# A change to a kernel

A Trainium2 kernel in raw Bass. Each change is traced through the code before it is run; then its result is given, and at the end why.

## The inputs

From the reference program:

~~~python
D_MODEL = 1024
BATCH = 1
SEQ = 256
DEPTH = 2
WINDOWS = (128, 512, 2048)
DILATIONS = (1, 4, 16)
N_GROUPS = 3
HEADS_PER_GROUP = 8
HEAD_DIM = 128
N_ATTN_HEADS = N_GROUPS * HEADS_PER_GROUP
ATTN_OUT_WIDTH = HEADS_PER_GROUP * HEAD_DIM
QKV_WIDTH = N_GROUPS * 3 * HEADS_PER_GROUP * HEAD_DIM
NUM_BUCKETS = 32
MAX_DISTANCE = 2048
LRU_WIDTH = D_MODEL
LRU_BLOCKS = 4
LRU_BLOCK_WIDTH = LRU_WIDTH // LRU_BLOCKS
LRU_CONV_WIDTH = 4
LRU_C = 8.0
D_FF = 3 * D_MODEL
FFN_CONV_WIDTH = 3
RMS_EPS = 1e-6
NEG_INF = -1e30
N_ATTN_LAYERS = (DEPTH + 1) // 2
N_LRU_LAYERS = DEPTH // 2
DEPTH_2 = 1
CTX_LEN = 256
GRID_W = 64
N_HEADS_GDN = 4
N_HEADS_RET = 4
W_GDN = N_HEADS_GDN * HEAD_DIM
W_RET = N_HEADS_RET * HEAD_DIM
MIX_WIDTH = W_GDN + W_RET
IN_COLS = 4 * W_GDN + 4 * N_HEADS_GDN + 4 * W_RET
CONV_K = 5
CHUNK = 64
D_FF_2 = ((8 * D_MODEL + 3 * 256 - 1) // (3 * 256)) * 256
ROPE_THETA = 10000.0
ROPE_SEQ_PAIRS = 16
ROPE_ROW_PAIRS = 24
ROPE_COL_PAIRS = 24
NORM_EPS = 1e-6
def setup_inputs(seed=0):
    out = dict(first_inputs(seed))
    for name, value in second_inputs(seed + 1).items():
        if name != "x":
            out[name + "_2"] = value
    return out
def setup_inputs(seed=0):
    import zlib
    import numpy as np
    out = dict(_drawn_inputs(seed))
    spreads = {}
    factors = {'lru_ga_b': 8.0,
     'lru_gx_b': 8.0,
     'ada_b_2': 3.05,
     'norm_mix_g_2': 3.425,
     'norm_ffn_g_2': 3.069,
     'gdn_a_log_2': 3.271,
     'gdn_norm_g_2': 8.0,
     'ret_norm_g_2': 6.952}
    for name, (base, spread) in spreads.items():
        noise = np.random.default_rng([zlib.crc32(name.encode()), seed]).standard_normal(out[name].shape)
        drawn = base * np.exp(spread * noise) if base else spread * noise
        out[name] = jnp.asarray(drawn.astype(out[name].dtype))
    for name, factor in factors.items():
        out[name] = (out[name] * factor).astype(out[name].dtype)
    return out
~~~

## The kernel

This version passes the check below. Parts that the changes do not touch are left out, as marked.

~~~python
from contextlib import ExitStack
import numpy as np
import concourse.bass as bass
from concourse import mybir
F32 = mybir.dt.float32
F32R = mybir.dt.float32r
ALU = mybir.AluOpType
ACT = mybir.ActivationFunctionType
AX = mybir.AxisListType
P = 128
D = 1024
KT = D // P
TT = 2
S = TT * P
EPS = 1e-6
NS = 3
SLOT = 4096
HD_SCALE = float(P) ** -0.5
GROUPS = 3
HEADS = 8
# ... lines 21 to 33 left out
BLK = 16
NB = P // BLK
NPARTS, PARTS_AT = 3, 13312
# ... lines 37 to 71 left out
STREAM = stream_order()
NCH = len(STREAM)
POSITION = {c: i for i, c in enumerate(STREAM)}
def build_program(nc, A, out):
    ctx = ExitStack()
    with ctx:
        def sb(name, shape):
            return ctx.enter_context(nc.sbuf_tensor(name, shape, F32))
        sems = {}
        def S_(name):
            if name not in sems:
                sems[name] = ctx.enter_context(nc.semaphore(name))
            return sems[name]
        ring = sb("ring", [P, NS, SLOT])
        x = sb("x", [P, TT, D])
        gains = sb("gains", [P, 2, D])
        gates = sb("gates", [P, 2, D])
# ... lines 89 to 92 left out
        modT = sb("modT", [P, 48, 2])
# ... lines 94 to 96 left out
        arena_space = nc.sbuf_tensor("arena", [P, 31744], F32)
        arena = arena_space.__enter__()
# ... lines 99 to 104 stand in the diff
        block_inverses = nc.dram_tensor("block_inverses", [NB, TT2 * H4, 2, BLK, BLK], F32)
        ident = cst[:, C_ID, :]
        def region(start, *shape):
            n = int(np.prod(shape))
            assert start + n <= 31744, (start, shape)
            v = arena[:, start:start + n]
            if len(shape) == 1:
                return v
            names = "abcd"[:len(shape)]
            return v.rearrange(f"p ({' '.join(names)}) -> p {' '.join(names)}",
                               **{k: m for k, m in zip(names, shape)})
        def pcol(name, i=0, n=1):
            return par[:, PC[name] + i:PC[name] + i + n]
        xn = region(0, TT, D)
        hT = region(2048, KT, S)
        bias = region(4096, HEADS, GROUPS, S)
        V = region(10240, TT, GROUPS, 4, P)
# ... lines 122 to 135 left out
        ti = region(10240, KT, S)
        av = region(12288, KT, S)
# ... lines 138 to 144 stand in the diff
            i = POSITION[chunk]
            pe.wait_ge(S_(f"landed{i % NS}"), 16 * (i // NS + 1))
            return ring[:, i % NS, :]
# ... lines 148 to 154 stand in the diff
                for t in range(TT):
                    self.ready(act, t)
                    nc.scalar.activation(xn[:, t, :], self.src[:, t, :], ACT.Square,
                                         accum_out=small[:, self.col + t:self.col + t + 1]).then_inc(S_("norm_squared"), 1)
            def pool(self, pool):
                rstd(pool, "norm", self.index, self.col)
            def vector_scale(self, dve):
                for t in range(TT):
                    dve.wait_ge(S_("norm_rstd"), TT * self.index + t + 1)
                    nc.vector.tensor_scalar(self.scaled[:, t, :], self.src[:, t, :],
                                            smallp[:, self.col + t:self.col + t + 1], None, ALU.mult).then_inc(S_("norm_scaled"), 1)
            def tensor(self, pe):
                for t in range(TT):
                    pe.wait_ge(S_("norm_scaled"), TT * self.index + t + 1)
                    for k in range(KT):
                        o = ps[:, self.banks[k // 2], (k % 2) * S + t * P:(k % 2) * S + (t + 1) * P]
# ... lines 171 to 177 stand in the diff
                    eng.wait_ge(S_("norm_transposed"), KT // 2 * self.index + k // 2 + 1)
                    src = ps[:, self.banks[k // 2], (k % 2) * S:(k % 2 + 1) * S]
                    done = S_(("norm_out_scalar", "norm_out_vector")[which])
                    if which == 0:
                        b = self.shift(k) if self.shift else 0.0
                        nc.scalar.activation(self.dst[:, k, :], src, ACT.Identity, scale=self.gain(k), bias=b).then_inc(done, 1)
                    elif self.shift:
                        nc.vector.tensor_scalar(self.dst[:, k, :], src, self.gain(k), self.shift(k), ALU.mult, ALU.add).then_inc(done, 1)
                    else:
                        nc.vector.tensor_scalar(self.dst[:, k, :], src, self.gain(k), None, ALU.mult).then_inc(done, 1)
            def done(self, eng):
                eng.wait_ge(S_("norm_out_scalar"), KT // 2 * (self.index + 1))
                eng.wait_ge(S_("norm_out_vector"), KT // 2 * (self.index + 1))
        def rstd(pool, name, index, col):
            for t in range(TT):
                pool.wait_ge(S_(name + "_squared"), TT * index + t + 1)
                c = slice(col + t, col + t + 1)
                nc.gpsimd.tensor_scalar(smallp[:, 32 + col + t:33 + col + t], small[:, c], 1.0 / D, EPS, ALU.mult, ALU.add).then_inc(S_("pool_step"), 1)
                pool_steps[0] += 1
# ... lines 197 to 227 stand in the diff
                    pe.wait_ge(S_("low_parts"), n + 1)
                    frees = kk % 4 == 3 or kk == self.tiles - 1
                    for t in range(TT):
                        for x_part, w_part in ((1, 0), (0, 0), (0, 1)):
                            for half in range(2):
                                w0 = half * 512
                                last = nc.tensor.matmul(ps[:, 2 * t + half, :], parts[:, n % NPARTS, x_part, D + t * P:D + (t + 1) * P],
                                                        parts[:, n % NPARTS, w_part, w0:w0 + 512],
                                                        start=kk == 0 and x_part == 1, stop=kk == self.tiles - 1 and w_part == 1)
                                if frees:
                                    last.then_inc(S_("chunk_used"), 1)
                                    frees = False
                    last.then_inc(S_("parts_used"), 1)
            def done(self, eng):
                eng.wait_ge(S_("parts_used"), self.first + self.tiles)
        class Residual:
            def __init__(self, index, col, gain, product, normed=True, gain_ready=None):
                self.index, self.col, self.gain, self.normed, self.gain_ready = index, col, gain, normed, gain_ready
                self.product = product
            def y_ready(self, eng, t):
                if isinstance(self.product, SplitProjection):
                    self.product.done(eng)
                elif t == 0:
                    eng.wait_ge(S_("out_y"), 1)
# ... lines 252 to 255 left out
            def scalar(self, act):
                if not self.normed:
                    return
                for t in range(TT):
                    self.y_ready(act, t)
                    nc.scalar.activation(xn[:, t, :].rearrange("p (a b) -> p a b", a=2), self.y(t), ACT.Square,
                                         accum_out=small[:, self.col + t:self.col + t + 1]).then_inc(S_("out_squared"), 1)
# ... lines 263 to 265 left out
            def vector(self, dve):
                self.gain_ready(dve)
                g = self.gain.rearrange("p (a b) -> p a b", a=2)
                for t in range(TT):
                    tmp = xn[:, t, :].rearrange("p (a b) -> p a b", a=2)
                    if self.normed:
                        dve.wait_ge(S_("out_rstd"), TT * self.index + t + 1)
                        nc.vector.scalar_tensor_tensor(tmp, self.y(t), smallp[:, self.col + t:self.col + t + 1], g, ALU.mult, ALU.mult).then_inc(S_("out_gained"), 1)
# ... lines 274 to 276 left out
                    dve.wait_ge(S_("out_gained"), TT * self.index + t + 1)
                    nc.vector.tensor_tensor(x[:, t, :], x[:, t, :], xn[:, t, :], ALU.add).then_inc(S_("out_x"), 1)
            def x_ready(self, eng, t):
                eng.wait_ge(S_("out_x"), TT * self.index + t + 1)
# ... lines 281 to 289 stand in the diff
        r_mix1 = Residual(2, 10, gains[:, 0, :], p_mix1, gain_ready=gain_ready(2))
        r_ffn1 = Residual(3, 14, gains[:, 1, :], p_ffn1, gain_ready=gain_ready(3))
# ... lines 292 to 300 stand in the diff
        rope = region(8192, TT2, 2, P)
        lvl = region(9216, 2 * LEVELS + 1, P)
# ... lines 303 to 387 left out
        yT = region(2048, KT, S)
# ... lines 389 to 395 stand in the diff
        block = ctx.enter_context(nc.Block())
        @block.sync
        def _(sp):
            sp.dma_start(x[:, :, :], A["x"].rearrange("(t p) d -> p t d", p=P)).then_inc(S_("x_in"), 16)
            sp.dma_start(cst[:, :, :], A["cst"][:, 0:6, :]).then_inc(S_("cst_in"), 16)
            for s in range(NS):
                sp.dma_start(ring[:, s, :], A["W"][s]).then_inc(S_(f"landed{s}"), 16)
            with sp.Fori(1, NCH // NS) as r:
                for s in range(NS):
                    sp.wait_ge(S_("chunk_used"), NS * (r - 1) + s + 1)
                    sp.dma_start(ring[:, s, :], A["W"][r * NS + s]).then_inc(S_(f"landed{s}"), 16)
            for i in range(NCH // NS * NS, NCH):
                sp.wait_ge(S_("chunk_used"), i - NS + 1)
                sp.dma_start(ring[:, i % NS, :], A["W"][i]).then_inc(S_(f"landed{i % NS}"), 16)
            for t in range(TT):
                sp.wait_ge(S_("final"), t + 1)
                sp.dma_start(out[t * P:(t + 1) * P, :], xn[:, t, :]).then_inc(S_("stored"), 16)
            sp.wait_ge(S_("stored"), 16 * TT)
        @block.gpsimd
        def _(pool):
# ... lines 416 to 448 left out
        def _(act):
# ... lines 450 to 463 left out
            for kind, a, g in ORDER:
                if kind in "VK":
                    for n in range(2):
# ... lines 467 to 471 left out
                        src = ps[:, unit % 3, :]
                        if kind == "V":
                            if a == 1:
                                act.wait_ge(S_("head_out"), 4)
                            dst = V[:, n, g, :, :].rearrange("p a b -> p (a b)")
                        else:
                            if a >= 2:
                                act.wait_ge(S_("scores"), 2 * a - 2)
                            dst = QKb[a % 2][:, g, 2 * n:2 * n + 2, :].rearrange("p a b -> p (a b)")
                        nc_a.activation(dst, src, ACT.Copy).then_inc(S_("proj_out"), 1)
                    if (kind, a, g) == ("V", 0, 2):
                        act.wait_ge(S_("table_out"), 16)
                        for h in range(HEADS):
                            skew = bass.AP(table, P - 1 + h * P * copies, [[copies - 1, P], [WLEN, GROUPS], [1, S]])
                            act.dma_start(bias[:, h, :, :], skew).then_inc(S_("bias_in"), 16)
# ... lines 487 to 492 left out
                elif kind == "T":
                    if a:
                        act.wait_ge(S_("head_out"), a)
                    for n, m in ((0, 4), (1, 4), (2, 1)):
                        act.wait_ge(S_("pT"), 3 * a + n + 1)
                        src = ps[:, 6 + n % 2, 0:m * P].rearrange("p (a b) -> p a b", a=m)
                        nc_a.activation(PT[:, 4 * n:4 * n + m, :], src, ACT.Copy).then_inc(S_("pT_out"), 1)
                else:
                    act.wait_ge(S_("head_out"), a + 1)
                    nc_a.activation(oT[:, a, :].rearrange("p (t q) -> p t q", t=2), ps[:, 7, 0:S].rearrange("p (t q) -> p t q", t=2), ACT.Copy).then_inc(S_("oT"), 1)
            def ada_rows(i):
                chunk_done(act, ("ada", i, 0))
# ... lines 505 to 513 stand in the diff
                        ft = 2 * j + n % 2 + FT * (n // 2)
                        src = ps[:, 4 + 2 * (j % 2) + n // 2, (n % 2) * S:(n % 2 + 1) * S]
                        last = nc_a.activation(u[j % 2][:, n, :], src, ACT.Identity,
                                               scale=pcol("ffn_conv_w", (layer * 3 + 2) * 48 + ft), bias=pcol("ffn_conv_b", layer * 48 + ft))
# ... lines 518 to 533 stand in the diff
                ada_rows(i)
            n_mix1.scalar_square(act)
            n_mix1.evacuate(act, 0)
            act.wait_ge(S_("lru_consts"), 1)
            def lru_taps(i):
                chunk_done(act, ("lin", i, 0))
                for n in range(2):
                    ft = 2 * i + n
                    nc_a.activation(xc[:, ft, :], ps[:, 4 + 2 * (i % 2), n * S:(n + 1) * S], ACT.Identity,
                                    scale=pcol("lru_conv_w", 24 + ft), bias=pcol("lru_conv_b", ft)).then_inc(S_("lru_tap"), 1)
                nc_a.activation(gb[:, 2 * i:2 * i + 2, :].rearrange("p a b -> p (a b)"), ps[:, 5 + 2 * (i % 2), :], ACT.Copy).then_inc(S_("lru_gb"), 1)
            def lru_gates(i):
                act.wait_ge(S_("lgate"), i + 1)
                for n in range(2):
                    ft = 2 * i + n
                    nc_a.activation(tr[:, ft, :], ps[:, 2 * (i % 2), n * S:(n + 1) * S], ACT.Tanh, scale=0.5, bias=small[:, 112 + ft:113 + ft])
                    nc_a.activation(ti[:, ft, :], ps[:, 2 * (i % 2) + 1, n * S:(n + 1) * S], ACT.Tanh, scale=0.5, bias=small[:, 120 + ft:121 + ft]).then_inc(S_("lru_tanh"), 1)
                for n in range(2):
# ... lines 552 to 554 left out
                    nc_a.activation(th[:, ft, :], tr[:, ft, :], ACT.Tanh, scale=small[:, 136 + ft:137 + ft], bias=small[:, 136 + ft:137 + ft]).then_inc(S_("lru_exp"), 1)
# ... lines 556 to 563 left out
            p_mix1.scalar(act)
            r_mix1.scalar(act)
# ... lines 566 to 573 stand in the diff
            act.dma_start(rope[:, :, :, :], A["rope"]).then_inc(S_("rope_in"), 16)
            act.dma_start(lvl[:, :, :], A["cst"][:, 6:, :]).then_inc(S_("lvl_in"), 16)
# ... lines 576 to 584 left out
            def conv_taps(n):
# ... lines 586 to 592 left out
                nc_a.activation(cu[n % 2][:, 0:w], ps[:, n % 8, 0:w], ACT.Identity, scale=hw2[:, 2 * 12 + n:2 * 12 + n + 1]).then_inc(S_("qkv_tap"), 1)
# ... lines 594 to 601 left out
            for n, (what, t) in enumerate(TOKU):
                unit_done(act, n)
                src = ps[:, (12 + n) % 8, :]
                if what in ("z", "rg"):
                    dst = (zt if what == "z" else rgt)[:, t - TT, :]
# ... lines 607 to 620 left out
            for n in range(len(TRANS)):
                what, t = TRANS[n]
                if what in ("rqT", "rkT", "knT", "qnT"):
                    act.wait_ge(S_("trans"), n + 1)
                    dst = {"rqT": rqT, "rkT": rkT, "knT": kT, "qnT": qT}[what]
# ... lines 626 to 661 left out
            for step in range(STEPS):
                for d in DIRS:
                    act.wait_ge(S_("X_turned"), nth(step, d))
                    nc_a.activation(XT[d], B4(4 * d), ACT.Copy).then_inc(S_("XT_in"), 1)
# ... lines 666 to 675 left out
                if step:
                    for d in DIRS:
                        act.wait_ge(S_("wT"), nth(step - 1, d))
                        nc_a.activation(wT[d], B4(4 * d), ACT.Copy, scale=-1.0).then_inc(S_("wT_out"), 1)
                for d in DIRS:
                    act.wait_ge(S_("vnew"), nth(step, d))
                    nc_a.activation(vnew[d], B4(4 * d + 1), ACT.Copy).then_inc(S_("vnew_out"), 1)
            for i, t in enumerate((1, 0)):
                act.wait_ge(S_("o_out"), 7 + i)
                head_squares(0, t)
            for bank, k in ((5, 4), (7, 6), (4, 0)):
# ... lines 687 to 698 stand in the diff
                nc_a.activation(xn[:, t, :], x[:, t, :], ACT.Square, accum_out=small[:, 26 + t:27 + t]).then_inc(S_("last_squared"), 1)
        @block.vector
        def _(dve):
# ... lines 702 to 714 left out
            v.tensor_tensor(wtab[0:HEADS, :, :], ps[0:HEADS, 0:3, 0:WLEN], negm[0:HEADS, :, :], ALU.add).then_inc(S_("table"), 1)
# ... lines 716 to 733 left out
            def ada_out(i):
                dve.wait_ge(S_("ada_t"), i + 1)
                if i // 2 in (2, 5):
                    dve.wait_ge(S_("gate_bias_in"), 32)
                    gg = gates[:, (i // 2) // 3, (i % 2) * 512:(i % 2 + 1) * 512]
                    v.tensor_tensor(gg, gg, ps[:, 7, :], ALU.add).then_inc(S_("ada_out"), 1)
# ... lines 740 to 746 stand in the diff
                        for n in range(4):
                            ft = 2 * j + n % 2 + FT * (n // 2)
                            src = ps[:, 4 + 2 * (j % 2) + n // 2, (n % 2) * S:(n % 2 + 1) * S - sh]
                            dst = u[j % 2][:, n, sh:S]
                            last = v.scalar_tensor_tensor(dst, src, pcol("ffn_conv_w", (layer * 3 + tap) * 48 + ft), dst, ALU.mult, ALU.add)
                        if tap:
                            link(last)
# ... lines 754 to 759 stand in the diff
                link(v.tensor_tensor(w, w, e, ALU.mult))
                link(v.tensor_tensor(w2, w, w, ALU.mult))
                link(v.tensor_scalar(acc, w2, 2.0 / 15, 2.0 / 13, ALU.mult, ALU.add))
                for c in (11, 9, 7, 5, 3, 1):
                    link(v.tensor_tensor(acc, acc, w2, ALU.mult))
                    link(v.tensor_scalar(acc, acc, 2.0 / c, None, ALU.add))
                link(v.tensor_tensor(acc, acc, w, ALU.mult))
            p_mix0.vector(dve)
            r_mix0.vector(dve)
# ... lines 769 to 775 stand in the diff
            link(v.tensor_scalar(tmpc[:, 0:8], lam, -1.0, None, ALU.mult))
            v.tensor_tensor(tmpc[:, 0:8], tmpc[:, 0:8], lam, ALU.min).then_inc(S_("lam_abs"), 1)
            dve.wait_ge(S_("lam_exp"), 1)
            log1p_exp_neg(tmpc[:, 0:8], tmpc[:, 8:16], tmpc[:, 16:24], tmpc[:, 24:32], 8)
            link(v.tensor_scalar(tmpc[:, 0:8], lam, 0.0, None, ALU.min))
# ... lines 781 to 787 stand in the diff
                ada_out(i)
            n_mix1.vector_scale(dve)
            n_mix1.evacuate(dve, 1)
            def lru_conv(i):
                dve.wait_ge(S_("lru_tap"), 2 * i + 2)
                for sh in (1, 2, 3):
                    for n in range(2):
                        ft = 2 * i + n
                        dst = xc[:, ft, sh:S]
                        src = ps[:, 4 + 2 * (i % 2), n * S:(n + 1) * S - sh]
                        last = v.scalar_tensor_tensor(dst, src, pcol("lru_conv_w", (3 - sh) * 8 + ft), dst, ALU.mult, ALU.add)
# ... lines 799 to 816 left out
            for ft in range(KT):
                last = v.tensor_tensor_scan(th[:, ft, :], av[:, ft, :], ti[:, ft, :], 0.0, ALU.mult, ALU.add)
# ... lines 819 to 821 left out
            p_mix1.vector(dve)
            r_mix1.vector(dve)
# ... lines 824 to 831 stand in the diff
            for i in range(9, 12):
                ada_out(i)
            for at, name, blk, which in ((0, "mix_g2", 8, 0), (8, "mix_g2", 8, 1), (16, "ffn_g2", 32, 0)):
                v.scalar_tensor_tensor(modc[:, at:at + 8], modT[:, blk:blk + 8, which:which + 1].rearrange("p a b -> p (a b)"),
                                       1.0, pcol(name, 0, 8), ALU.add, ALU.mult).then_inc(S_("modc"), 1)
            v.tensor_scalar(hw2[:, :], pcol("conv_w2", 0, 60), 0.5, None, ALU.mult).then_inc(S_("half_w"), 1)
            dve.wait_ge(S_("modc"), 3)
# ... lines 839 to 842 left out
            for n in range(12):
# ... lines 844 to 859 left out
                dst = (qT[:, n, :] if n < 4 else kT[:, n - 4, :] if n < 8 else vT[:, n - 8, :])
                v.scalar_tensor_tensor(dst, ct[n % 2][:, 0:w], 1.0, cu[n % 2][:, 0:w], ALU.add, ALU.mult).then_inc(S_("qkv_silu"), 1)
            dve.wait_ge(S_("rope_in"), 16)
            for n, (what, t) in enumerate(TOKU):
                src = ps[:, (12 + n) % 8, :]
                s3 = src.rearrange("p (h d) -> p h d", h=H4)
                if what in ("z", "rg"):
                    dst = (zt if what == "z" else rgt)[:, t - TT, :]
                    dve.wait_ge(S_("tok_act"), TOKA[n] + 1)
                    v.scalar_tensor_tensor(dst, dst, 1.0, src, ALU.add, ALU.mult).then_inc(S_("tok_v"), 1)
                elif what in ("rq", "rk"):
                    unit_done(dve, n)
                    dst = rq[:, t - TT, :, :] if what == "rq" else rk[:, t, :, :]
# ... lines 873 to 900 left out
            for n in range(len(TRANS)):
                what, t = TRANS[n]
                if what in ("v", "kn", "qn"):
# ... lines 904 to 906 left out
                    else:
                        c = 8 + t * 4 if what == "kn" else (t - TT) * 4
                        dst = kn[:, t, :, :] if what == "kn" else qn[:, t - TT, :, :]
# ... lines 910 to 921 left out
            def output_part(kind, step, d, inter, inner):
# ... lines 923 to 925 left out
                done = 4 * (kind == 0) + later(step, d)
# ... lines 927 to 963 left out
            def invert_blocks():
                dve.wait_ge(S_("blocks_in"), 16 * 2 * NB)
                for i in range(1, BLK):
                    for d in DIRS:
                        done = slice(BLK - i, BLK) if d else slice(0, i)
# ... lines 969 to 973 left out
                    for d in DIRS:
                        done = slice(BLK - i, BLK) if d else slice(0, i)
# ... lines 976 to 1096 left out
            for i, t in enumerate((1, 0)):
                dve.wait_ge(S_("head_sq"), 8 + 4 * (i + 1))
                c = 144 + 4 * t
                v.tensor_scalar(small[:, c + 16:c + 20], small[:, c:c + 4], 1.0 / P, EPS, ALU.mult, ALU.add).then_inc(S_("head_var"), 1)
# ... lines 1101 to 1105 left out
                last.then_inc(S_("mixed"), 1)
            dve.wait_ge(S_("yT"), 4)
# ... lines 1108 to 1120 stand in the diff
            for t in range(TT):
                dve.wait_ge(S_("last_rstd"), t + 1)
                v.scalar_tensor_tensor(xn[:, t, :], x[:, t, :], smallp[:, 26 + t:27 + t], gains[:, 0, :], ALU.mult, ALU.mult).then_inc(S_("final"), 1)
        @block.tensor
        def _(pe):
# ... lines 1126 to 1128 left out
            for g in range(GROUPS):
                last = mm(ps[0:HEADS, g, 0:WLEN], relb[0:BUCKETS, HEADS * g:HEADS * (g + 1)], onehot[0:BUCKETS, g, :], True, True)
# ... lines 1131 to 1183 left out
            def out_projection(chunks, src, tiles, order=None, between=None):
                order = order or range(len(chunks))
                for ci in order:
                    chunk = chunks[ci]
                    w = landed(pe, chunk).rearrange("p (k n) -> p k n", k=4)
                    ks = [k for k in range(4) if 4 * ci + k < tiles]
                    for t in range(TT):
                        for n in range(2):
                            for k in ks:
                                kk = 4 * ci + k
# ... lines 1194 to 1197 left out
                    last.then_inc(S_("chunk_used"), 1)
                    if between and ci == order[0]:
                        between()
            def ada(i, first):
# ... lines 1202 to 1207 left out
                last.then_inc(S_("chunk_used"), 1)
                if not first:
                    ada_turn(i - 1)
            def ada_turn(i):
# ... lines 1212 to 1214 left out
                if i // 2 in (2, 5):
                    last = mm(ps[:, 7, :], sel[:, :], row[:, i % 2, :], True, True)
# ... lines 1217 to 1220 left out
            def ada_three(i):
                for n in range(3):
# ... lines 1223 to 1245 stand in the diff
            n_mix1.done(pe)
            def lru_proj(i):
                w = landed(pe, ("lin", i, 0)).rearrange("p (k n) -> p k n", k=KT)
# ... lines 1249 to 1251 left out
                for n in range(4):
                    for k in range(KT):
                        last = mm(ps[:, 4 + 2 * (i % 2) + n // 2, (n % 2) * S:(n % 2 + 1) * S], w[:, k, n * P:(n + 1) * P], hT[:, k, :],
                                  k == 0, k == KT - 1)
                last.then_inc(S_("chunk_used"), 1)
            def lru_gate(i, w):
# ... lines 1258 to 1260 left out
                for which in range(2):
                    for n in range(2):
                        for k in range(2):
                            last = mm(ps[:, 2 * (i % 2) + which, n * S:(n + 1) * S], w[:, which, i, k, n * P:(n + 1) * P], xc[:, 2 * i + k, :],
# ... lines 1265 to 1268 left out
            for i in range(1, 4):
                lru_proj(i)
                lru_gate(i - 1, lgw)
            lru_gate(3, lgw)
            pe.wait_ge(S_("lT"), 1)
            p_mix1.tensor(pe)
# ... lines 1275 to 1281 stand in the diff
            n_ctx.tensor(pe)
            n_ctx.done(pe)
            n_lat.tensor(pe)
            n_lat.done(pe)
            for c in range(3):
                w = landed(pe, ("win", c, 0)).rearrange("p (k n) -> p k n", k=KT)
                for m in range(H4):
# ... lines 1289 to 1294 left out
                    last.then_inc(S_("qkv" if m < 3 else "chunk_used"), 1)
# ... lines 1296 to 1328 left out
            for n, (what, t) in enumerate(TRANS):
                if n >= 8:
                    trans_out(pe, n - 8)
                src = {"v": vT, "kn": kT, "qn": qT}.get(what)
# ... lines 1333 to 1366 left out
                    heads(2 + t % 2, tile(kT, t), tile(kT, t)).then_inc(S_("kk"), 1)
# ... lines 1368 to 1477 left out
            pe.wait_ge(S_("o_out"), 8)
# ... lines 1479 to 1493 stand in the diff
def tiles(w):
    k, n = w.shape[0] // P, w.shape[1]
# ... lines 1496 to 1600 left out
~~~

## The check

Each version is built for the chip and then run in the instruction-level simulator with its race detector on. The run must end, and the outputs must be finite and agree with the reference within bounds. A version can fail by a data race, a semaphore race, a deadlock, NaN or inf, wrong values, a read of memory that it has not written, or a refusal by the build. The simulator fills memory that was never written with NaN and refuses most reads of bytes that still belong to an earlier tile.

## Change 1, to the kernel above

~~~diff
--- before.py
+++ after.py
@@ -99,6 +99,7 @@
         arena_space.__exit__(None, None, None)
         sb("below_parts", [P, PARTS_AT])
         parts = ctx.enter_context(nc.sbuf_tensor("parts", [P, NPARTS, 2, D + S], F32R))
+        hparts = ctx.enter_context(nc.sbuf_tensor("hparts", [P, 2, KT, S], F32R))
         ps = ctx.enter_context(nc.psum_tensor("ps", [P, 8, 512], F32))
         table = nc.dram_tensor("distance_tables", [HEADS, P, GROUPS * WLEN], F32)
         matrices = nc.dram_tensor("matrices", [2, P, TT2, H4, P], F32)
@@ -138,7 +139,7 @@
         th = region(14336, KT, S)
         mu = region(16384, KT, S)
         lT = region(21504, KT, S)
-        lgw = region(24576, 2, 4, 2, S)
+        lgw = region(27648, 2, 4, 2, S)
         def mm(o, l, r, start, stop):
             return nc.tensor.matmul(o, l, r, start=start, stop=stop)
         def landed(pe, chunk):
@@ -148,7 +149,8 @@
         def chunk_done(eng, chunk):
             eng.wait_ge(S_("chunk_used"), POSITION[chunk] + 1)
         class Norm:
-            def __init__(self, index, col, src, scaled, dst, gain, shift, ready, banks=(4, 5, 6, 7)):
+            def __init__(self, index, col, src, scaled, dst, gain, shift, ready, banks=(4, 5, 6, 7), split=False):
+                self.split = split
                 self.index, self.col, self.src, self.scaled, self.dst = index, col, src, scaled, dst
                 self.gain, self.shift, self.ready, self.banks = gain, shift, ready, banks
             def scalar_square(self, act):
@@ -171,7 +173,32 @@
                         last = nc.tensor.transpose(o, self.scaled[:, t, k * P:(k + 1) * P], ident)
                         if t == TT - 1 and k % 2:
                             last.then_inc(S_("norm_transposed"), 1)
+            def evacuate_parts(self, eng, which):
+                for b in range(KT // 2):
+                    if which == 0:
+                        eng.wait_ge(S_("norm_transposed"), KT // 2 * self.index + b + 1)
+                        for k in (2 * b, 2 * b + 1):
+                            last = nc.scalar.activation(hparts[:, 0, k, :], ps[:, self.banks[b], (k % 2) * S:(k % 2 + 1) * S], ACT.Identity,
+                                                        scale=self.gain(k), bias=self.shift(k) if self.shift else 0.0)
+                        last.then_inc(S_("norm_out_scalar"), 1)
+                    else:
+                        eng.wait_ge(S_("norm_out_scalar"), KT // 2 * self.index + b + 1)
+                        for k in (2 * b, 2 * b + 1):
+                            src = ps[:, self.banks[b], (k % 2) * S:(k % 2 + 1) * S]
+                            if self.shift:
+                                last = nc.vector.tensor_scalar(self.dst[:, k, :], src, self.gain(k), self.shift(k), ALU.mult, ALU.add)
+                            else:
+                                last = nc.vector.scalar_tensor_tensor(hparts[:, 1, k, :], src, self.gain(k), hparts[:, 0, k, :],
+                                                                      ALU.mult, ALU.subtract)
+                        if self.shift:
+                            last.then_inc(S_("shifted"), 1)
+                            eng.wait_ge(S_("shifted"), b + 1)
+                            last = nc.vector.tensor_tensor(hparts[:, 1, 2 * b:2 * b + 2, :], self.dst[:, 2 * b:2 * b + 2, :],
+                                                           hparts[:, 0, 2 * b:2 * b + 2, :], ALU.subtract)
+                        last.then_inc(S_("norm_out_vector"), 1)
             def evacuate(self, eng, which):
+                if self.split:
+                    return self.evacuate_parts(eng, which)
                 for k in range(KT):
                     if k // 2 % 2 != which:
                         continue
@@ -197,31 +224,73 @@
                 pool.wait_ge(S_("pool_step"), pool_steps[0])
                 nc.gpsimd.tensor_tensor(smallp[:, c], smallp[:, 32 + col + t:33 + col + t], smallp[:, 31:32], ALU.pow).then_inc(S_(name + "_rstd"), 1)
         pool_steps = [0]
+        UNITS = []
+        units_split = {"high": 0, "low": 0}
+        def high_parts(act, end):
+            for n in range(units_split["high"], end):
+                chunk, weights, inputs, ready = UNITS[n]
+                if n == 0 or UNITS[n - 1][0] != chunk:
+                    landed(act, chunk)
+                if inputs is not None:
+                    ready(act)
+                if n >= NPARTS:
+                    act.wait_ge(S_("parts_used"), n - NPARTS + 1)
+                last = nc.scalar.activation(unit_weights(n, 0, weights), weights, ACT.Copy)
+                if inputs is not None:
+                    last = nc.scalar.activation(parts[:, n % NPARTS, 0, D:D + S], inputs, ACT.Copy)
+                last.then_inc(S_("high_parts"), 1)
+            units_split["high"] = max(units_split["high"], end)
+        def low_parts(dve, end):
+            for n in range(units_split["low"], end):
+                _, weights, inputs, _ = UNITS[n]
+                dve.wait_ge(S_("high_parts"), n + 1)
+                last = nc.vector.tensor_tensor(unit_weights(n, 1, weights), weights, unit_weights(n, 0, weights), ALU.subtract)
+                if inputs is not None:
+                    last = nc.vector.tensor_tensor(parts[:, n % NPARTS, 1, D:D + S], inputs, parts[:, n % NPARTS, 0, D:D + S], ALU.subtract)
+                last.then_inc(S_("low_parts"), 1)
+            units_split["low"] = max(units_split["low"], end)
+        def unit_weights(n, part, like):
+            w = parts[:, n % NPARTS, part, 0:D]
+            return w if len(like.shape) == 2 else w.rearrange("p (k n) -> p k n", n=P)
+        def slot(chunk):
+            return ring[:, POSITION[chunk] % NS, :]
+        class SplitUp:
+            def __init__(self, chunks, out_waits):
+                self.chunks, self.out_waits = chunks, out_waits
+                self.first = len(UNITS)
+                for c in chunks:
+                    for n in range(4):
+                        UNITS.append((c, slot(c).rearrange("p (k n) -> p k n", k=KT)[:, :, n * P:(n + 1) * P], None, None))
+            def upto(self, j):
+                return self.first + 4 * (j + 1) + NPARTS
+            def done(self, eng, j):
+                eng.wait_ge(S_("parts_used"), self.first + 4 * (j + 1))
+            def tensor(self, pe):
+                for j in range(len(self.chunks)):
+                    if j >= 2:
+                        self.out_waits(pe, j - 2)
+                    for n in range(4):
+                        u = self.first + 4 * j + n
+                        pe.wait_ge(S_("low_parts"), u + 1)
+                        for k in range(KT):
+                            for w_part, x_part in ((0, 1), (0, 0), (1, 0)):
+                                last = nc.tensor.matmul(ps[:, 4 + 2 * (j % 2) + n // 2, (n % 2) * S:(n % 2 + 1) * S],
+                                                        parts[:, u % NPARTS, w_part, k * P:(k + 1) * P], hparts[:, x_part, k, :],
+                                                        start=k == 0 and x_part == 1, stop=k == KT - 1 and w_part == 1)
+                                if n == 3 and k == 0 and x_part == 1:
+                                    last.then_inc(S_("chunk_used"), 1)
+                        last.then_inc(S_("parts_used"), 1)
         class SplitProjection:
-            tiles_before = 0
             def __init__(self, chunks, src, tiles, ready):
-                self.chunks, self.src, self.tiles, self.ready = chunks, src, tiles, ready
-                self.first = SplitProjection.tiles_before
-                SplitProjection.tiles_before += tiles
-            def weights(self, kk):
-                return ring[:, POSITION[self.chunks[kk // 4]] % NS, kk % 4 * D:(kk % 4 + 1) * D]
+                self.tiles = tiles
+                self.first = len(UNITS)
+                for kk in range(tiles):
+                    c = chunks[kk // 4]
+                    UNITS.append((c, slot(c)[:, kk % 4 * D:(kk % 4 + 1) * D], src[:, kk, :], lambda e, kk=kk: ready(e, kk)))
             def scalar(self, act):
-                for kk in range(self.tiles):
-                    n = self.first + kk
-                    if kk % 4 == 0:
-                        landed(act, self.chunks[kk // 4])
-                    self.ready(act, kk)
-                    if n >= NPARTS:
-                        act.wait_ge(S_("parts_used"), n - NPARTS + 1)
-                    nc.scalar.activation(parts[:, n % NPARTS, 0, 0:D], self.weights(kk), ACT.Copy)
-                    nc.scalar.activation(parts[:, n % NPARTS, 0, D:D + S], self.src[:, kk, :], ACT.Copy).then_inc(S_("high_parts"), 1)
+                high_parts(act, self.first + self.tiles)
             def vector(self, dve):
-                for kk in range(self.tiles):
-                    n = self.first + kk
-                    dve.wait_ge(S_("high_parts"), n + 1)
-                    nc.vector.tensor_tensor(parts[:, n % NPARTS, 1, 0:D], self.weights(kk), parts[:, n % NPARTS, 0, 0:D], ALU.subtract)
-                    nc.vector.tensor_tensor(parts[:, n % NPARTS, 1, D:D + S], self.src[:, kk, :], parts[:, n % NPARTS, 0, D:D + S],
-                                            ALU.subtract).then_inc(S_("low_parts"), 1)
+                low_parts(dve, self.first + self.tiles)
             def tensor(self, pe):
                 for kk in range(self.tiles):
                     n = self.first + kk
@@ -281,9 +350,12 @@
         def gain_ready(i):
             return lambda dve: dve.wait_ge(S_("gain"), 16 * (i + 1))
         p_mix0 = SplitProjection([("wo", i, 0) for i in range(2)], oT, KT, lambda e, kk: e.wait_ge(S_("oT"), HEADS))
+        up_ffn0 = SplitUp([("up", 0, j) for j in range(12)], lambda e, j: e.wait_ge(S_("conv"), j + 1))
         p_ffn0 = SplitProjection([("down", 0, i) for i in range(6)], aT, FT, lambda e, kk: e.wait_ge(S_("aT"), kk // 2 + 1))
         p_mix1 = SplitProjection([("lout", i, 0) for i in range(2)], lT, KT, lambda e, kk: e.wait_ge(S_("lT"), 1))
+        up_ffn1 = SplitUp([("up", 1, j) for j in range(12)], lambda e, j: e.wait_ge(S_("conv"), 12 + j + 1))
         p_ffn1 = SplitProjection([("down", 1, i) for i in range(6)], aT, FT, lambda e, kk: e.wait_ge(S_("aT"), 12 + kk // 2 + 1))
+        up_ffn2 = SplitUp([("up2", j, 0) for j in range(11)], lambda e, j: e.wait_ge(S_("aT2"), j + 1))
         p_ffn2 = SplitProjection([("down2", i, 0) for i in range(6)], aT, FT2, lambda e, kk: e.wait_ge(S_("aT2"), kk // 2 + 1))
         r_mix0 = Residual(0, 2, gains[:, 0, :], p_mix0, gain_ready=gain_ready(0))
         r_ffn0 = Residual(1, 6, gains[:, 1, :], p_ffn0, gain_ready=gain_ready(1))
@@ -292,9 +364,9 @@
         r_mix2 = Residual(4, 20, gates[:, 0, :], ("wo2", 0, 0), normed=False, gain_ready=lambda e: e.wait_ge(S_("ada_out"), 12))
         r_ffn2 = Residual(5, 24, gates[:, 1, :], p_ffn2, normed=False, gain_ready=lambda e: e.wait_ge(S_("ada_out"), 12))
         n_mix0 = Norm(0, 0, x, xn, hT, lambda k: pcol("mix_pre", k), None, lambda e, t: e.wait_ge(S_("x_in"), 16))
-        n_ffn0 = Norm(1, 4, x, xn, hT, lambda k: pcol("ffn_pre", k), None, r_mix0.x_ready)
+        n_ffn0 = Norm(1, 4, x, xn, hT, lambda k: pcol("ffn_pre", k), None, r_mix0.x_ready, split=True)
         n_mix1 = Norm(2, 8, x, xn, hT, lambda k: pcol("mix_pre", 8 + k), None, r_ffn0.x_ready)
-        n_ffn1 = Norm(3, 12, x, xn, hT, lambda k: pcol("ffn_pre", 8 + k), None, r_mix1.x_ready)
+        n_ffn1 = Norm(3, 12, x, xn, hT, lambda k: pcol("ffn_pre", 8 + k), None, r_mix1.x_ready, split=True)
         hT2 = region(2048, KT, 2 * S)
         ctxx = region(6144, TT, D)
         modc = small[:, 96:96 + 24]
@@ -389,7 +461,7 @@
         n_ctx = Norm(4, 16, ctxx, ctxx, hT2[:, :, 0:S], lambda k: modc[:, 8 + k:9 + k], lambda k: modT[:, k, 1:2],
                      lambda e, t: (e.wait_ge(S_("ctx_in"), 16), r_ffn1.x_ready(e, t)))
         n_lat = Norm(5, 18, x, xn, hT2[:, :, S:2 * S], lambda k: modc[:, k:k + 1], lambda k: modT[:, k, 0:1], r_ffn1.x_ready)
-        n_ffn2 = Norm(6, 22, x, xn, hT, lambda k: modc[:, 16 + k:17 + k], lambda k: modT[:, 24 + k, 0:1], r_mix2.x_ready)
+        n_ffn2 = Norm(6, 22, x, xn, hT, lambda k: modc[:, 16 + k:17 + k], lambda k: modT[:, 24 + k, 0:1], r_mix2.x_ready, split=True)
         ORDER = attention_order()
         proj = [c for c in ORDER if c[0] in "VK"]
         UNIT = {c: 2 * i for i, c in enumerate(proj)}
@@ -505,9 +577,9 @@
                 if i >= 2:
                     act.wait_ge(S_("ada_t"), i - 1)
                 nc_a.activation(row[:, i % 2, :], ps[0:2, 5 + i % 2, :], ACT.Copy).then_inc(S_("ada_row_out"), 1)
-            def gated_ffn(layer):
+            def gated_ffn(layer, up):
                 for j in range(12):
-                    chunk_done(act, ("up", layer, j))
+                    up.done(act, j)
                     if j >= 2:
                         act.wait_ge(S_("aT"), 12 * layer + j - 1)
                     for n in range(4):
@@ -518,16 +590,19 @@
                     last.then_inc(S_("tap"), 1)
                     act.wait_ge(S_("conv"), 12 * layer + j + 1)
                     nc_a.activation(gl[j % 2][:, :, :], u[j % 2][:, 0:2, :], ACT.Gelu_apprx_tanh).then_inc(S_("gelu"), 1)
+                    high_parts(act, up.upto(j + 1))
             p_mix0.scalar(act)
             r_mix0.scalar(act)
             for i in range(0, 3):
                 ada_rows(i)
             n_ffn0.scalar_square(act)
+            high_parts(act, up_ffn0.upto(-1))
             n_ffn0.evacuate(act, 0)
+            high_parts(act, up_ffn0.upto(0))
             act.dma_start(lgw[:, :, :, :, :], A["gate_w"]).then_inc(S_("gate_w_in"), 16)
             act.wait_ge(S_("lam_abs"), 1)
             nc_a.activation(tmpc[:, 0:8], tmpc[:, 0:8], ACT.Exp).then_inc(S_("lam_exp"), 1)
-            gated_ffn(0)
+            gated_ffn(0, up_ffn0)
             p_ffn0.scalar(act)
             r_ffn0.scalar(act)
             for i in range(3, 6):
@@ -566,8 +641,10 @@
             for i in range(6, 9):
                 ada_rows(i)
             n_ffn1.scalar_square(act)
+            high_parts(act, up_ffn1.upto(-1))
             n_ffn1.evacuate(act, 0)
-            gated_ffn(1)
+            high_parts(act, up_ffn1.upto(0))
+            gated_ffn(1, up_ffn1)
             p_ffn1.scalar(act)
             r_ffn1.scalar(act)
             act.dma_start(ctxx[:, :, :], A["ctx"].rearrange("(t p) d -> p t d", p=P)).then_inc(S_("ctx_in"), 16)
@@ -687,12 +764,15 @@
                 act.wait_ge(S_("yT"), {4: 1, 6: 2, 0: 3}[k])
                 nc_a.activation(yT[:, k:k + 2, :].rearrange("p a b -> p (a b)"), ps[:, bank, :], ACT.Copy).then_inc(S_("yT_a"), 1)
             n_ffn2.scalar_square(act)
+            high_parts(act, up_ffn2.upto(-1))
             n_ffn2.evacuate(act, 0)
+            high_parts(act, up_ffn2.upto(0))
             for j in range(11):
-                chunk_done(act, ("up2", j, 0))
+                up_ffn2.done(act, j)
                 if j >= 2:
                     act.wait_ge(S_("aT2"), j - 1)
                 nc_a.activation(gl[j % 2].rearrange("p a b -> p (a b)"), ps[:, 4 + 2 * (j % 2), :], ACT.Tanh, scale=0.5).then_inc(S_("tanh2"), 1)
+                high_parts(act, up_ffn2.upto(j + 1))
             p_ffn2.scalar(act)
             for t in range(TT):
                 r_ffn2.x_ready(act, t)
@@ -740,7 +820,7 @@
                 else:
                     v.tensor_tensor(modT[:, 4 * i:4 * i + 4, :], ps[:, 7, 0:8].rearrange("p (a b) -> p a b", a=4),
                                     pcol("ada_b", 4 * i, 4).unsqueeze(2).to_broadcast([P, 4, 2]), ALU.add).then_inc(S_("ada_out"), 1)
-            def gated_ffn(layer):
+            def gated_ffn(layer, up):
                 for j in range(12):
                     dve.wait_ge(S_("tap"), 12 * layer + j + 1)
                     for tap, sh in ((1, 1), (0, 2)):
@@ -754,6 +834,7 @@
                     last.then_inc(S_("conv"), 1)
                     dve.wait_ge(S_("gelu"), 12 * layer + j + 1)
                     v.tensor_tensor(aT[:, 2 * j:2 * j + 2, :], gl[j % 2][:, :, :], u[j % 2][:, 2:4, :], ALU.mult).then_inc(S_("aT"), 1)
+                    low_parts(dve, up.upto(j + 1))
             def log1p_exp_neg(e, w, w2, acc, n):
                 link(v.tensor_scalar(w, e, 2.0, None, ALU.add))
                 link(v.reciprocal(w, w))
@@ -769,7 +850,9 @@
             for i in range(0, 3):
                 ada_out(i)
             n_ffn0.vector_scale(dve)
+            low_parts(dve, up_ffn0.upto(-1))
             n_ffn0.evacuate(dve, 1)
+            low_parts(dve, up_ffn0.upto(0))
             dve.wait_ge(S_("par_in"), 16)
             v.tensor_scalar(small[:, 112:128], pcol("ga_b", 0, 16), 0.5, None, ALU.mult)
             lam = pcol("lam", 0, 8)
@@ -781,7 +864,7 @@
             link(v.tensor_tensor(tmpc[:, 0:8], tmpc[:, 0:8], tmpc[:, 24:32], ALU.subtract))
             v.tensor_scalar(small[:, 128:136], tmpc[:, 0:8], 4.0, None, ALU.mult)
             v.tensor_scalar(small[:, 136:144], tmpc[:, 0:8], -4.0, None, ALU.mult).then_inc(S_("lru_consts"), 1)
-            gated_ffn(0)
+            gated_ffn(0, up_ffn0)
             p_ffn0.vector(dve)
             r_ffn0.vector(dve)
             for i in range(3, 6):
@@ -824,8 +907,10 @@
             for i in range(6, 9):
                 ada_out(i)
             n_ffn1.vector_scale(dve)
+            low_parts(dve, up_ffn1.upto(-1))
             n_ffn1.evacuate(dve, 1)
-            gated_ffn(1)
+            low_parts(dve, up_ffn1.upto(0))
+            gated_ffn(1, up_ffn1)
             p_ffn1.vector(dve)
             r_ffn1.vector(dve)
             n_ctx.vector_scale(dve)
@@ -1108,13 +1193,16 @@
             v.tensor_copy(yT[:, 2:4, :].rearrange("p a b -> p (a b)"), ps[:, 6, :]).then_inc(S_("yT_v"), 1)
             r_mix2.vector(dve)
             n_ffn2.vector_scale(dve)
+            low_parts(dve, up_ffn2.upto(-1))
             n_ffn2.evacuate(dve, 1)
+            low_parts(dve, up_ffn2.upto(0))
             for j in range(11):
                 g_, u_ = ps[:, 4 + 2 * (j % 2), :], ps[:, 5 + 2 * (j % 2), :]
                 glj = gl[j % 2].rearrange("p a b -> p (a b)")
                 dve.wait_ge(S_("tanh2"), j + 1)
                 link(v.scalar_tensor_tensor(glj, glj, 1.0, g_, ALU.add, ALU.mult))
                 v.scalar_tensor_tensor(aT[:, 2 * j:2 * j + 2, :].rearrange("p a b -> p (a b)"), glj, 0.5, u_, ALU.mult, ALU.mult).then_inc(S_("aT2"), 1)
+                low_parts(dve, up_ffn2.upto(j + 1))
             p_ffn2.vector(dve)
             r_ffn2.vector(dve)
             dve.wait_ge(S_("gain"), 16 * 5)
@@ -1223,23 +1311,13 @@
                     ada(i + n, n == 0)
                 ada_turn(i + 2)
                 pe.wait_ge(S_("ada_out"), i + 3)
-            def gated_up(layer):
-                for j in range(12):
-                    w = landed(pe, ("up", layer, j)).rearrange("p (k n) -> p k n", k=KT)
-                    if j >= 2:
-                        pe.wait_ge(S_("conv"), 12 * layer + j - 1)
-                    for n in range(4):
-                        for k in range(KT):
-                            last = mm(ps[:, 4 + 2 * (j % 2) + n // 2, (n % 2) * S:(n % 2 + 1) * S], w[:, k, n * P:(n + 1) * P], hT[:, k, :],
-                                      k == 0, k == KT - 1)
-                    last.then_inc(S_("chunk_used"), 1)
             pe.wait_ge(S_("oT"), HEADS)
             pe.wait_ge(S_("sel_in"), 16)
             p_mix0.tensor(pe)
             ada_three(0)
             n_ffn0.tensor(pe)
             n_ffn0.done(pe)
-            gated_up(0)
+            up_ffn0.tensor(pe)
             p_ffn0.tensor(pe)
             ada_three(3)
             n_mix1.tensor(pe)
@@ -1275,7 +1353,7 @@
             ada_three(6)
             n_ffn1.tensor(pe)
             n_ffn1.done(pe)
-            gated_up(1)
+            up_ffn1.tensor(pe)
             p_ffn1.tensor(pe)
             ada_three(9)
             pe.wait_ge(S_("modc"), 3)
@@ -1479,15 +1557,7 @@
             out_projection([("wo2", i, 0) for i in range(2)], yT, 8, order=(1, 0), between=delta_transposes)
             n_ffn2.tensor(pe)
             n_ffn2.done(pe)
-            for j in range(11):
-                w = landed(pe, ("up2", j, 0)).rearrange("p (k n) -> p k n", k=KT)
-                if j >= 2:
-                    pe.wait_ge(S_("aT2"), j - 1)
-                for n in range(4):
-                    for k in range(KT):
-                        last = mm(ps[:, 4 + 2 * (j % 2) + n // 2, (n % 2) * S:(n % 2 + 1) * S], w[:, k, n * P:(n + 1) * P], hT[:, k, :],
-                                  k == 0, k == KT - 1)
-                last.then_inc(S_("chunk_used"), 1)
+            up_ffn2.tensor(pe)
             p_ffn2.tensor(pe)
 def cols(a):
     return np.ascontiguousarray(a.reshape(-1, P).T)
~~~

### Trace

1. Hunks in order.
 - `hparts` [P,2,KT,S] F32R is allocated after `parts`.
 - `lgw` moves from 24576 to 27648.
 - `Norm` gains `split` and `evacuate_parts`, touching PSUM banks 4-7, `hparts`, `norm_out_scalar`, `norm_out_vector` and the new `shifted`.
 - `UNITS`, `high_parts`, `low_parts` and `SplitUp` are added. `SplitProjection` is rebuilt on them, with `parts` slots n%3 and the semaphores `high_parts`, `low_parts`, `parts_used`, `chunk_used`.
 - Three `SplitUp` objects are made, and n_ffn0, n_ffn1 and n_ffn2 become split.
 - On ACT, `chunk_done` becomes `up.done`, and `high_parts` calls are interleaved. DVE gets the matching `low_parts` calls.
 - On PE, `gated_up` and the up2 loop are replaced by `SplitUp.tensor`.

2. Space, in floats from the arena start. `below_parts` covers 0..13312. `parts` is 3·2·1280 = 7680, so 13312..20992. `hparts` is 2·8·256 = 4096, so 20992..25088, which is below 31744. The old `lgw` at 24576..28672 would overlap `hparts`. The new one is 27648 + 4096 = 31744, and `region` asserts `start + n <= 31744`, which holds exactly. The homes of `aT`, `u`, `gl` and `oT` are left out, so their distance from 13312..25088 during the FFN cannot be read here.

3. Does `lT` (21504..23552), which overlaps `hparts`, get overwritten while still read? ACT writes `hparts` for n_ffn1 after `norm_transposed`. PE issues those transposes after `p_mix1.tensor`, whose matmuls waited on `low_parts`. So both the ACT and the DVE reads of `lT` are finished. For ffn0 the same chain covers whatever attention left there.

4. Unit numbering by construction: p_mix0 0-7, up_ffn0 8-55, p_ffn0 56-79, p_mix1 80-87, up_ffn1 88-135, p_ffn1 136-159, up_ffn2 160-203. FT2 is 2816/128 = 22, so p_ffn2 is 204-225. PE runs them in that order, and every unit increments `parts_used` once. The Python counters in `units_split` advance the same way on ACT and DVE.

5. Norm counts. Unsplit, each engine evacuates four k values. Split, each engine increments once per b, again four. `done` waits for 4·(index+1) on both, so 8 for n_ffn0, and it matches. DVE waits `norm_out_scalar` ≥ 4·index+b+1 before it reads bank b, so ACT is out of that bank and, through ACT, PE's transpose is done. ACT may then be in bank b+1, a different bank.

6. Shifted case, n_ffn2 only. DVE writes `dst` for two k values, increments `shifted`, waits b+1, then subtracts. The VectorE page of the Trainium skill says a same-engine read after write is unsafe without a semaphore. `eng.wait_ge(S_("shifted"), b + 1)` supplies it, and one user makes b+1 right. `hT` shares bytes with `yT`, but PE has finished reading `yT` before its transposes.

7. Operands. `scalar_tensor_tensor` takes one PSUM tensor and one SBUF tensor, so the PSUM page's limit of one PSUM tensor input holds. It computes src·gain − high, the correct sign for a low part. Outputs go to SBUF as F32R. The unit's weights [P,8,128] match `unit_weights`' rearrangement with n=P, and PE slices `k * P:(k + 1) * P` of that same layout.

8. Accumulation: the pairs are (0,1), (0,0), (1,0). Start falls on k=0 with x_part=1, the first matmul. Stop falls on k=7 with w_part=1, the last. Does n=1 clearing bank 4's bits hurt n=0? No: unit n=0 is complete by then, and the PSUM page says that only bits are cleared, not data.

9. Deadlock at the start of ffn0. ACT's `upto(-1)` = 11 makes units 8-10, which need `parts_used` 6, 7, 8. p_mix0 gives 8. DVE does its lows after `vector_scale`, so PE can transpose. `upto(0)` = 15 reaches n=14, needing `parts_used` 12. PE needs `n_ffn0.done`, which both evacuations supply before this call, then unit 11. Unit 11's high needs `parts_used` 9, which is unit 8. This moves.

10. Middle trip j=5, layer 0. ACT, after gelu, goes to `upto(6)` = 8+28+3 = 39, so n=38, needing `parts_used` 36: chunk 6 complete. PE's chunk 6 waits `conv` ≥ 5 and DVE has reached 6. Chunk 7 must have landed: its ring slot is freed by chunk 4, complete already. DVE waits gelu 6, writes `aT`, then makes the lows. There is no cycle.

11. Last trips. At j=10, `upto(11)` = 59 takes p_ffn0 units 56-58, with `aT` ≥ 1, 1, 2. PE's chunk 11 waits `conv` ≥ 10. At j=11, `upto(12)` = 63 takes n=62 (kk=6), with `aT` ≥ 4 and `parts_used` 60, which PE gets from its first four down units in banks 0-3. Layer 1 adds 12 to each `conv` and `aT` threshold. In ffn2, j=10 gives 160+51 = 211, so n=210, kk=6, `aT2` ≥ 4 of 10 already made, and `parts_used` 208 is reachable. `p_ffn0.scalar` resumes at 63, with nothing doubled.

12. Is the ring freed too early? `chunk_used` fires on the first matmul of unit n=3, after `low_parts` u+1. ACT's and DVE's raw reads of all four units precede that, and later matmuls read only `parts` and `hparts`. One increment per chunk is kept. `stream_order` is left out, but PE visits chunks in the same order as before. The landed wait sits at each chunk's first unit on ACT, and DVE inherits it through `high_parts`.

13. Slot reuse and removed waits. ACT overwrites `parts[n % 3]` after `parts_used` ≥ n−2, so PE is done with unit n−3, and the DVE read of its high part precedes PE. `up.done(j)` waits for 8+4(j+1), so all of both banks is written before the taps. DVE follows through `tap` or `tanh2`. PE's `out_waits(j - 2)` gives `conv` ≥ j−1, 12+j−1 and `aT2` ≥ j−1, the old values.

14. ffn2's early writes of `parts`: the `parts_used` wait was met long before, so could mixer data in 13312..20992 still be in use? ACT comes from `scalar_square`, whose ready is `r_mix2.x_ready`. That stands behind `out_x`, and DVE behind `out_y` from the last projection, to which the mixer's printed work leads.

15. `lgw`'s DMA is issued after evacuation and `upto(0)`, thus after all attention matmuls. What the recurrent layer keeps at 28672..31744 is left out. The printed regions there end at 23552.

16. Nothing found fails. The riskiest new access is ACT's early write of `parts` for the up chunks, beside live FFN buffers of unprinted address. Against PE's reads of the same `parts` slot, its ordering is closed by `act.wait_ge(S_("parts_used"), n - NPARTS + 1)`. The remaining doubt is an unseen overlap. The forecast is a pass.

Verdict before the run: it passes the check (chance of passing: 82 in 100).

### Result

The version passed the check.

## Why change 1 passed

A near version deadlocked:

~~~text
DeadlockException: Deadlock detected!
simulate(): machine quiescent with 67 timeline(s) still parked — deadlock:
  core 0 I-11118: parked on SemWait { wait: SyncWait { sync_type: semaphore, id: 105, ant_name: Some("chunk_used"), wait_mode: sem_ge_reg, wait_value: None, wait_reg: Some("SP_tmp_86") }, receive_overhead_ns: 0 }
  core 0 I-145: parked on SemWait { wait: SyncWait { sync_type: semaphore, id: 113, ant_name: Some("out_squared"), wait_mode: sem_ge_imm, wait_value: Some(3), wait_reg: None }, receive_overhead_ns: 35 }
[cut]
~~~

From that version to this one (the hunks that bear on the fault; 2 others are left out):

~~~diff
--- before.py
+++ after.py
@@ -591,5 +591,5 @@
                     act.wait_ge(S_("conv"), 12 * layer + j + 1)
                     nc_a.activation(gl[j % 2][:, :, :], u[j % 2][:, 0:2, :], ACT.Gelu_apprx_tanh).then_inc(S_("gelu"), 1)
-                    high_parts(act, up.upto(j) + 4)
+                    high_parts(act, up.upto(j + 1))
             p_mix0.scalar(act)
             r_mix0.scalar(act)
@@ -599,4 +599,5 @@
             high_parts(act, up_ffn0.upto(-1))
             n_ffn0.evacuate(act, 0)
+            high_parts(act, up_ffn0.upto(0))
             act.dma_start(lgw[:, :, :, :, :], A["gate_w"]).then_inc(S_("gate_w_in"), 16)
             act.wait_ge(S_("lam_abs"), 1)
@@ -643,4 +644,5 @@
             high_parts(act, up_ffn1.upto(-1))
             n_ffn1.evacuate(act, 0)
+            high_parts(act, up_ffn1.upto(0))
             gated_ffn(1, up_ffn1)
             p_ffn1.scalar(act)
@@ -765,4 +767,5 @@
             high_parts(act, up_ffn2.upto(-1))
             n_ffn2.evacuate(act, 0)
+            high_parts(act, up_ffn2.upto(0))
             for j in range(11):
                 up_ffn2.done(act, j)
@@ -832,5 +835,5 @@
                     dve.wait_ge(S_("gelu"), 12 * layer + j + 1)
                     v.tensor_tensor(aT[:, 2 * j:2 * j + 2, :], gl[j % 2][:, :, :], u[j % 2][:, 2:4, :], ALU.mult).then_inc(S_("aT"), 1)
-                    low_parts(dve, up.upto(j) + 4)
+                    low_parts(dve, up.upto(j + 1))
             def log1p_exp_neg(e, w, w2, acc, n):
                 link(v.tensor_scalar(w, e, 2.0, None, ALU.add))
@@ -850,4 +853,5 @@
             low_parts(dve, up_ffn0.upto(-1))
             n_ffn0.evacuate(dve, 1)
+            low_parts(dve, up_ffn0.upto(0))
             dve.wait_ge(S_("par_in"), 16)
             v.tensor_scalar(small[:, 112:128], pcol("ga_b", 0, 16), 0.5, None, ALU.mult)
@@ -906,4 +910,5 @@
             low_parts(dve, up_ffn1.upto(-1))
             n_ffn1.evacuate(dve, 1)
+            low_parts(dve, up_ffn1.upto(0))
             gated_ffn(1, up_ffn1)
             p_ffn1.vector(dve)
@@ -1191,4 +1196,5 @@
             low_parts(dve, up_ffn2.upto(-1))
             n_ffn2.evacuate(dve, 1)
+            low_parts(dve, up_ffn2.upto(0))
             for j in range(11):
                 g_, u_ = ps[:, 4 + 2 * (j % 2), :], ps[:, 5 + 2 * (j % 2), :]
~~~

The riskiest place is the hand-over to `gated_ffn`. ACT opens trip 0 with `up.done(act, j)`, which waits for `parts_used` of `self.first + 4 * (j + 1)`, 12 for up_ffn0. PE can reach 12 only if unit 11 has been split. `upto(-1)` ends at 8 + 0 + 3 = 11, so it makes only units 8, 9 and 10. `high_parts(act, up_ffn0.upto(0))`, and the same call to `low_parts` on DVE, bring the end to 15 before the loop.

The near version lacks those calls. Its in-loop `upto(j) + 4` equals `upto(j + 1)`, so only the calls before the loop matter. There ACT waits for 12 in front of the line that would split unit 11, DVE waits for `tap` from ACT, and PE waits for `low_parts` of 12.

The message fits. `out_squared` of 3 is `TT * index + t + 1` for index 1, t = 0, so r_ffn0 never squared. The SP queue stands on `chunk_used`, likely because the chunk's last unit is never reached. The cut list does not show ACT or PE.

The rule comes from the code: a wait must not precede, on its own queue, the work that lets it be met. Later trips hold, since trip j ends by splitting three units past chunk j + 1.

On a chip. No chip run of this version is shown, and a pass in the simulator leaves that open.

The trace in hindsight. The forecast was right. Step 9 decided it: `upto(0)` = 15, unit 14 needs `parts_used` 12, unit 11 needs 9, and unit 8 supplies that. It showed that the calls themselves do not block, but did not spell out that trip 0's wait for 12 depends on this call; step 13 gave that count. Steps 10 and 11 recount correctly: 39 and 36, 59, 63 and 60, 211 and 208. Steps 2, 12, 14 and 15 leaned on left-out lines: buffer addresses, stream order, mixer work and recurrent-layer storage. The pass settles those for the simulator only. Step 16 ranked a `parts` overlap above the split-ahead count that the near version got wrong.

To carry over. When an engine prepares operands ahead for another engine and also waits on that engine's result, count the units issued before the first such wait: they must cover the whole first result, as must the units issued before each later wait.
